# A change to a kernel

A Trainium2 kernel in Tile. Each change is traced through the code before it is run; then its result is given, and at the end why.

## The inputs

From the reference program:

~~~python
D_MODEL = 2048
BATCH = 1
SEQ = 256
DEPTH = 1
LRU_W = D_MODEL // 2
LRU_BLOCKS = 8
LRU_BW = LRU_W // LRU_BLOCKS
CONV_W = 4
LRU_C = 8.0
ATT_DV = 128
ATT_DQK = ATT_DV // 2
ATT_HEADS = (D_MODEL - LRU_W) // ATT_DV
ATT_QK = 2 * ATT_HEADS * ATT_DQK
ATT_V = ATT_HEADS * ATT_DV
MIX_W = LRU_W + ATT_V
IN_W = 2 * LRU_W + 2 * ATT_QK + ATT_V
Q_BLOCK = 128
REL_BUCKETS = 32
REL_MAX_DIST = 128
FFN_HIDDEN = int(math.ceil(8 * D_MODEL / 3 / 256)) * 256
PLE_DIM = 256
LN_EPS = 1e-5
ALPHA = (2 * DEPTH) ** 0.25
BETA = (8 * DEPTH) ** -0.25
kernel_name = "hymba_rglru_diffattn_deepnorm_ple"
_first_inputs = setup_inputs
_narrow_inputs = setup_inputs
~~~

The reference program's inputs, by name, type and shape:

~~~text
x: float32 [1, 256, 2048]
p: float32 [1, 1, 256, 256]
w_in: float32 [1, 2048, 5120]
conv_w: float32 [1, 4, 1024]
conv_b: float32 [1, 1024]
lru_wa: float32 [1, 8, 128, 128]
lru_ba: float32 [1, 8, 128]
lru_wx: float32 [1, 8, 128, 128]
lru_bx: float32 [1, 8, 128]
lru_lambda: float32 [1, 1024]
diff_lq1: float32 [1, 64]
diff_lk1: float32 [1, 64]
diff_lq2: float32 [1, 64]
diff_lk2: float32 [1, 64]
diff_subln_g: float32 [1, 128]
rel_bias: float32 [32, 8]
w_out: float32 [1, 2048, 2048]
ln1_g: float32 [1, 2048]
ln1_b: float32 [1, 2048]
w_ffn_gate: float32 [1, 2048, 5632]
w_ffn_up: float32 [1, 2048, 5632]
w_ffn_down: float32 [1, 5632, 2048]
ln2_g: float32 [1, 2048]
ln2_b: float32 [1, 2048]
w_ple_gate: float32 [1, 2048, 2048]
b_ple_gate: float32 [1, 2048]
w_ple_proj: float32 [1, 256, 2048]
ln3_g: float32 [1, 2048]
ln3_b: float32 [1, 2048]
~~~

## The kernel

This version passes the check below. Parts that the changes do not touch are left out, as marked.

~~~python
import math
from contextlib import ExitStack
import numpy as np
import concourse.bass as bass
import concourse.tile as tile
from concourse import mybir
from concourse._compat import with_exitstack
from concourse.masks import make_identity
F32 = mybir.dt.float32
F32R = mybir.dt.float32r
BF16 = mybir.dt.bfloat16
AF = mybir.ActivationFunctionType
ALU = mybir.AluOpType
AX = mybir.AxisListType
PSUM = bass.MemoryType.PSUM
DRAM = bass.MemoryType.DRAM
P = 128
D = 2048
S = 256
KT = D // P
NB = 8
H = 8
FH = 5632
FT = FH // P
PLE = 256
EPS = 1e-5
ALPHA = 2 ** 0.25
LAM_INIT = 0.8 - 0.6 * math.exp(0.0)
SUB_SCALE = 1.0 - LAM_INIT
NBUCKET = 32
MAXDIST = 128
NEG = -1e37
FPARTS = ((0, 16), (16, 16), (32, 12))
RW = 384
WARM = 8
XCHUNKS = ((0, 1), (1, 1), (2, 2), (4, 2), (6, 2), (8, 2), (10, 2), (12, 2), (14, 2))
FIRST = 3
BUFS = 3
NORM1 = ("H s0 H", "u00 u01", "z00", "z01 H", "t01 t00 s1 x02", "l00", "v10 l01 x11 H u10 t02",
         "y02 z10 H", "u03 v01 t11 z03 L L l02 t03", "v11 u13 l03 z13 L", "t10 y11 v12 v00", "u12 z12",
         "l10 t12 l11 v13 L t13 l12", "L H l13 v03", "v02 L", "H", "P", "r02 r11 E")
NORM2 = ("s0 H", "", "u00 x01 z00 H", "t00 L t01 u02", "y01 x03 l00 H z02", "t02", "s1 l01",
         "L x10 L l02 H L", "x12 u11 t10", "y10 z11 l10", "t12 t11", "l11 y12 H u13 z13",
         "l12 t03 y03 r10", "H P", "l03 L t13 l13", "r01", "L r12 r03")
NSM = 32 + 8 * 4 + 1 + 64
PAIRS = KT // 2
SEVEN = 3
class Stream:
    def __init__(self, nc, pool, srcs, after_load, sevens, by_dma):
        self.by_dma = by_dma
        self.nc, self.pool, self.srcs, self.after_load = nc, pool, srcs, after_load
        self.sevens = sevens
        self.order = [(n, j) for n in range(len(srcs)) for j in range(4 if n in sevens else 2)]
        self.place = {key: i for i, key in enumerate(self.order)}
        self.sums, self.sums_pool = {}, None
        self.loaded = self.released = self.his = self.los = 0
        self.freed = self.seen = 0
        self.w32, self.parts, self.jobs, self.spare = {}, {}, [], []
        self.unit = 0
        self.held = False
    def split(self, hi, lo, src):
        self.nc.scalar.copy(hi, src)
        self.nc.vector.tensor_tensor(lo, src, hi.bitcast(F32), ALU.subtract)
    def new_load(self, w=None):
        w = w if w is not None else self.pool.tile([P, 2048], F32, tag="w32", name="w32", bufs=BUFS)
        self.w32[self.loaded] = w
        self.loaded += 1
        return w
    def new_half(self):
        i = self.his
        if len(self.order) - i <= len(self.spare):
            wh, wl = self.spare[len(self.order) - i - 1]
        else:
            wh = self.pool.tile([P, 1024], F32R, tag="wh", name="wh", bufs=2 * BUFS)
            wl = self.pool.tile([P, 1024], F32R, tag="wl", name="wl", bufs=2 * BUFS)
        self.parts[self.order[i]] = wh, wl
        self.his += 1
        return wh, wl
    def load(self):
        while self.loaded < min(max(self.released, FIRST) + BUFS, len(self.srcs)):
            n = self.loaded
            w = self.new_load()
            if isinstance(self.srcs[n], tuple):
                for i, src in enumerate(self.srcs[n]):
                    dst = w[:, i * 1024:(i + 1) * 1024].rearrange("p (f c) -> p f c", f=4)
                    self.nc.sync.dma_start(dst, src)
            else:
                for c in (slice(0, 1024), slice(1024, 2048)) if n == FIRST else (slice(0, 2048),):
                    self.nc.sync.dma_start(w[:, c], self.srcs[n][:, c])
            if n in self.after_load:
                self.after_load[n]()
    def blocks(self, n):
        return self.w32[n].rearrange("p (g f k c) -> p g f k c", g=2, f=4, k=2)
    def source(self, i):
        n, j = self.order[i]
        if n in self.sevens and j:
            if j == 1:
                return self.blocks(n)[:, 1, :, 1, :], 512
            return self.sums[n][:, (j - 2) * 1024:(j - 1) * 1024], 1024
        return self.w32[n][:, j * 1024:j * 1024 + 1024], 1024
    def shaped(self, t, src, cols):
        return t[:, :cols].rearrange("p (f c) -> p f c", f=4) if cols == 512 else t
    def add_up(self, n, j):
        add = lambda out, a, b: self.nc.vector.tensor_tensor(out, a, b, ALU.add)
        b = self.blocks(n)
        if j == 0:
            self.sums[n] = self.sums_pool.tile([P, 2048], F32, tag="T", name="sums", bufs=2)
        t = self.sums[n].rearrange("p (i f c) -> p i f c", i=4, f=4)
        if j == 0:
            w = self.w32[n]
            diagonal = bass.AP(w.tensor, w.offset, [w.ap[0], [1024 + P, 2], [2 * P, 4], [1, P]])
            add(t[:, 0:2], diagonal, b[:, 1, :, 0, :].unsqueeze(1).broadcast_to([P, 2, 4, P]))
        else:
            t1, t2, t4 = t[:, 0], t[:, 2], t[:, 3]
            add(t2, t1, b[:, 1, :, 1, :])
            add(t4, t2, b[:, 0, :, 1, :])
    def prepare_lo(self):
        n, j = self.order[self.los]
        wh, wl = self.parts[n, j]
        src, cols = self.source(self.los)
        if (n, j) not in self.by_dma:
            wh, wl = (self.shaped(t, src, cols) for t in (wh, wl))
            self.nc.vector.tensor_tensor(wl, src, wh.bitcast(F32), ALU.subtract)
        self.released += j == 1
        self.los += 1
        self.load()
    def prepare_hi(self):
        n, j = self.order[self.his]
        src, cols = self.source(self.his)
        wh, wl = self.new_half()
        self.nc.scalar.copy(self.shaped(wh, src, cols), src)
        if (n, j) in self.by_dma:
            self.nc.scalar.mul(wl, wh.bitcast(F32), -1.0)
            self.nc.gpsimd.dma_start(wl, src, accum_op=ALU.add)
        if n in self.sevens and j < 2:
            self.add_up(n, j)
    def room(self):
        spare = len(self.spare) if len(self.order) - self.his <= len(self.spare) else 0
        return self.his < min(self.seen + 2 * BUFS + spare, len(self.order)) and self.order[self.his][0] < self.loaded
    def prepare(self):
        if self.los < self.his:
            self.prepare_lo()
        self.load()
        if self.room():
            self.prepare_hi()
    def tick(self, prepare=True):
        for job in list(self.jobs):
            job[0] -= 1
            if job[0] <= 0:
                try:
                    job[0] = next(job[1]) or 1
                except StopIteration:
                    self.jobs.remove(job)
        if prepare and not self.held:
            self.prepare()
        self.seen = self.freed
    def start(self, job, wait=1):
        self.jobs.append([wait, job])
    def half(self, n, j):
        i = self.place[n, j]
        while i >= 2 * FIRST and self.los <= i:
            self.prepare()
        return self.parts[n, j]
    def free(self, n=1):
        self.freed += n
    def take(self, n=1):
        self.unit += n
        return self.unit - n
@with_exitstack
def tile_hybrid_layer(ctx: ExitStack, tc: tile.TileContext, t: dict):
    nc = tc.nc
    const = ctx.enter_context(tc.tile_pool(name="const", bufs=1))
    dram = ctx.enter_context(tc.tile_pool(name="dram", bufs=1, space=DRAM))
    wp = ctx.enter_context(tc.tile_pool(name="wp", bufs=1))
    act = ctx.enter_context(tc.tile_pool(name="act", bufs=1))
    pm = ctx.enter_context(tc.tile_pool(name="pm", bufs=4, space=PSUM))
    pa = ctx.enter_context(tc.tile_pool(name="pa", bufs=1, space=PSUM))
    OUT01 = [(blk, kq) for kq in (0, 2, 1, 3) for blk in range(2)]
    srcs = [t["w_a"][b] for b in range(NB)]
    srcs += [t["w_v"][blk, kq] for blk in range(2) for kq in range(4)]
    for h in range(H):
        srcs += [t["w_a"][i + h] for i in (16, 24, 8)]
    srcs += [t["w_out"][blk, kq] for blk, kq in OUT01]
    srcs += [t["w_out"][blk, kq] for blk in (2, 3) for kq in range(4)]
    srcs += [t["w_pp"][u] for u in range(2)]
    sevens, by_dma = set(), set()
    for f0, nf in FPARTS:
        for f in range(f0, f0 + nf, 4):
            sevens.update(range(len(srcs) + PAIRS - SEVEN, len(srcs) + PAIRS))
            by_dma.update((len(srcs) + m, 1) for m in range(PAIRS - SEVEN - 3, PAIRS - SEVEN))
            srcs += [tuple(t[w][f:f + 4, :, 2 * P * j:2 * P * (j + 1)].rearrange("f p c -> p f c")
                           for w in ("w_gate", "w_up")) for j in range(PAIRS)]
        srcs += [t["w_down"][f0 // 4 + kq, blk] for kq in range(nf // 4) for blk in range(2)]
        srcs += [t["w_down"][f0 // 4 + kq, blk] for blk in range(2, 4) for kq in range(nf // 4)]
    srcs += [t["w_pg"][blk, kq] for blk in range(4) for kq in range(4)]
    after_load = {}
    st = Stream(nc, wp, srcs, after_load, sevens, by_dma)
    def bank(name):
        return pm.tile([P, 512], F32, tag="mm", name=name)
    def aux(name):
        return pa.tile([P, 512], F32, tag="aux", name=name, bufs=2)
    def feature_rows(ps, n, xhl, k0, k1):
        for k in range(k0, k1):
            wh, wl = st.half(n, k // 8)
            c = slice((k % 8) * P, (k % 8 + 1) * P)
            nc.tensor.matmul(ps, wh[:, c], xhl[:, k, :], start=(k == 0), stop=False)
            nc.tensor.matmul(ps[:, :S], wl[:, c], xhl[:, k, :S], start=False, stop=(k == KT - 1))
    def feature_major(xhl, name, units=1):
        n = st.take(units)
        pss = [bank(name) for _ in range(units)]
        for q in range(4):
            for u, ps in enumerate(pss):
                feature_rows(ps, n + u, xhl, 4 * q, 4 * q + 4)
                st.free(q % 2)
                st.tick()
        return pss if units > 1 else pss[0]
    def gather(out, ps):
        nc.scalar.copy(out, ps[:, S:])
        yield
        nc.vector.tensor_tensor(out, ps[:, :S], out, ALU.add)
    def token_rows(ps, n, ahl, i, k, h, first, last, cols=slice(0, 512)):
        wh, wl = st.half(n, i // 2)
        c = slice((i % 2) * 512 + cols.start, (i % 2) * 512 + cols.stop)
        ah = ahl[:, k, h * P:(h + 1) * P]
        al = ahl[:, k, S + h * P:S + (h + 1) * P]
        nc.tensor.matmul(ps, ah, wh[:, c], start=first, stop=False)
        nc.tensor.matmul(ps, ah, wl[:, c], start=False, stop=False)
        nc.tensor.matmul(ps, al, wh[:, c], start=False, stop=last)
    def token_major(ps, ahl, kq, first, last):
        n = st.take()
        for i in range(4):
            for h in range(2):
                token_rows(ps[h], n, ahl, i, 4 * kq + i, h, first and i == 0, last and i == 3)
            st.free(i % 2)
            st.tick()
    def token_halves(ps, ahl, kqs, first, last, then=None):
        n = st.take(len(kqs))
        for h in range(2):
            for u, kq in enumerate(kqs):
                for i in range(4):
                    f = first and u == 0 and i == 0
                    e = last and u == len(kqs) - 1 and i == 3
                    token_rows(ps[h], n + u, ahl, i, 4 * kq + i, h, f, e)
                    if i % 2:
                        st.free(h)
                        st.tick()
            if h == 0 and then is not None:
                next(then)
                st.start(then)
    mixer = ExitStack()
    mx = mixer.enter_context(tc.tile_pool(name="mx", bufs=1))
    zero = const.tile([P, 512], BF16, name="zero")
    nc.vector.memset(zero, 0.0)
    wps = bank("wps")
    for i in range(WARM):
        nc.tensor.matmul(wps, zero[:, :P], zero, start=True, stop=True)
    small = const.tile([P, NSM], F32, name="small")
    lq = const.tile([P, 4, 64], F32, name="lq")
    oh = mx.tile([NBUCKET, RW], F32, tag="sc", name="oh", bufs=2)
    rb = mx.tile([NBUCKET, H], F32, name="rb")
    conv_w = small[:, 0:32].rearrange("p (b t) -> p b t", t=4)
    conv_b, lru_ba, lru_bx, lru_lam = (small[:, 32 + 8 * i:40 + 8 * i] for i in range(4))
    ln_cols = {n: small[:, 33 + 32 * n:65 + 32 * n].rearrange("p (a k) -> p a k", k=KT) for n in (1, 2)}
    ident = const.tile([P, P], F32, name="ident")
    make_identity(nc, ident)
    neghalf = const.tile([P, 2], F32, name="neghalf")
    nc.gpsimd.memset(neghalf, -0.5)
    tiny = const.tile([P, 1], F32, name="tiny")
    nc.gpsimd.memset(tiny, 2.0 ** -100)
    xhl = act.tile([P, KT, 2 * S], F32R, tag="B", name="xhl")
    xs = [mx.tile([P, 8, S], F32, tag=g, name="xs") for g in ("xc", "ga")]
    wg = []
    def load_gates():
        wg.append(mx.tile([P, NB, 2 * P], F32, tag="bt", name="wg"))
        nc.sync.dma_start(wg[0], t["lru_w"])
    def load_small():
        nc.sync.dma_start(small, t["small"])
        nc.sync.dma_start(lq, t["lqk"].partition_broadcast(P))
        nc.sync.dma_start(oh, t["onehot"])
        nc.sync.dma_start(rb, t["rel_bias"])
    after_load[FIRST] = load_small
    after_load[FIRST + 2] = load_gates
    w0 = act.tile([P, FIRST, 2048], F32, tag="A", name="w0")
# ... lines 284 to 290 left out
    st.load()
    first = [bank("xr") for _ in range(FIRST)]
    n0 = st.take(FIRST)
    for (k0, n), x in zip(XCHUNKS, x8):
        ks = slice(k0, k0 + n)
        st.split(xhl[:, ks, :S], xhl[:, ks, S:], x)
        for u in range(FIRST):
# ... lines 298 to 300 left out
            st.split(wh[:, cw], wl[:, cw], w32[u][:, c])
        for u, ps in enumerate(first):
            feature_rows(ps, n0 + u, xhl, k0, k0 + n)
            if (k0 + n) % 8 == 0:
                st.free()
            if k0 + n > 8:
                st.tick(prepare=False)
    st.los = 2 * FIRST
    st.released = FIRST
    g08 = const.tile([P, 1], F32, name="g08")
    sp = const.tile([P, 8, NB], F32, name="sp")
    sp4, spm8 = sp[:, 5, :], sp[:, 6, :]
    lt = const.tile([P, 2, 64], F32, name="lt")
    ls = const.tile([P, 4], F32, name="ls")
    neglam = ls[:, 3:4]
    def small_values():
# ... lines 317 to 322 left out
        yield
        nc.vector.tensor_scalar(g08, small[:, 64:65], SUB_SCALE, None, ALU.mult)
        nc.vector.tensor_tensor(ls[:, 2:3], ls[:, 1:2], ls[:, 0:1], ALU.subtract)
        nc.vector.tensor_scalar(neglam, ls[:, 2:3], LAM_INIT, None, ALU.subtract)
        nc.vector.tensor_scalar(s, e, 2.0, None, ALU.add)
        nc.vector.reciprocal(s, s)
        yield
        nc.vector.tensor_tensor(s, s, e, ALU.mult)
        nc.vector.tensor_tensor(s2, s, s, ALU.mult)
        nc.vector.tensor_scalar(pz, s2, 1.0 / 17, None, ALU.mult)
        for d in (15, 13, 11, 9, 7, 5, 3):
            if d in (13, 9, 5):
# ... lines 335 to 340 left out
        yield
        nc.vector.tensor_scalar(sp4, q, 4.0, None, ALU.mult)
        nc.vector.tensor_scalar(spm8, q, -8.0, None, ALU.mult)
    st.start(small_values(), 2)
    rv = mx.tile([H, RW], F32, tag="sc", name="rv", bufs=2)
    rd = dram.tile([H, P, RW], F32, name="rd")
    rd1 = dram.tile([H, RW], F32, name="rd1")
    def relative_bias():
        rps = aux("rps")
        nc.tensor.matmul(rps[:H, :RW], rb, oh, start=True, stop=True)
        yield
        nc.vector.tensor_copy(rv[:, :S], rps[:H, :S])
        nc.vector.memset(rv[:, S:], NEG)
        nc.gpsimd.dma_start(rd1, rv)
        nc.gpsimd.dma_start(rd, rd1.unsqueeze(1).broadcast_to([H, P, RW]))
    xc = mx.tile([P, NB, S], F32, tag="xc", name="xc")
    ga = mx.tile([P, NB, S], F32, tag="ga", name="ga")
    th = mx.tile([P, NB, S], F32, name="th")
    def lru_gates():
        whl = act.tile([P, 2, NB, 2 * P], F32R, tag="A", name="whl")
        for b in range(NB):
# ... lines 362 to 368 left out
            yhl = mx.tile([P, 2, S], F32R, tag="yhl", name="yhl", bufs=2)
# ... lines 370 to 375 left out
    def lru_gate(b, y, yhl, whl):
# ... lines 377 to 384 left out
        gx = mx.tile([P, S], F32, tag="gl", name="gx", bufs=2)
# ... lines 386 to 415 left out
    v = mx.tile([P, 2, H * P], F32, name="v")
    def keep_values(blk, ps):
        for h in range(2):
            nc.scalar.copy(v[:, h, blk * 512:(blk + 1) * 512], ps[h])
            yield
    bt = None
    for blk in range(2):
        ps = [bank("vps") for _ in range(2)]
        for kq in range(4):
# ... lines 425 to 427 left out
            if blk == 1 and kq == 0:
                bt = mx.tile([P, H, S], F32, tag="bt", name="bt")
                nc.gpsimd.dma_start(bt, bass.AP(rd.tensor, 127, [[RW - 1, P], [P * RW, H], [1, S]]))
        st.start(keep_values(blk, ps))
    mhl = act.tile([P, KT, 2 * S], F32R, tag="A", name="mhl")
    def lru_out(b, ps):
        yg = mx.tile([P, S], F32, tag="yg", name="yg", bufs=2)
        yield from gather(yg, ps)
        yield
        g = mx.tile([P, S], F32, tag="gl", name="gl", bufs=2)
# ... lines 438 to 450 left out
    SEG = ((0, 0, P), (1, P, S))
    khl = mx.tile([P, 2, 2, S], F32R, name="khl")
# ... lines 453 to 456 left out
    def attention(h, qps, kps):
        qT = mx.tile([P, S], F32, tag="qT", name="qT")
        qhl = mx.tile([P, 2, S], F32R, tag="yhl", name="qhl", bufs=2)
# ... lines 460 to 465 left out
        kT = mx.tile([P, S], F32, tag="kT", name="kT")
# ... lines 467 to 475 left out
        sps = pa.tile([P, 2, 512], F32, tag="sc", name="sps")
# ... lines 477 to 484 left out
        sc = mx.tile([P, 2, P + S], F32, tag="sc", name="sc", bufs=2)
        sm = mx.tile([P, 3, 4], F32, tag="st", name="sm", bufs=2)
# ... lines 487 to 499 left out
        at = mx.tile([P, P + S], F32, tag="at", name="at", bufs=2)
# ... lines 501 to 511 left out
        aT = mx.tile([P, 3, P], F32, tag="aT", name="aT")
# ... lines 513 to 520 left out
        o = mx.tile([P, 2, P], F32, tag="o", name="o", bufs=2)
        rs = mx.tile([P, 2], F32, tag="rs", name="rs", bufs=2)
# ... lines 523 to 542 left out
        st.start(attention(h, qps, lambda kps=kps: kps[0]))
# ... lines 544 to 551 left out
    late = ctx.enter_context(tc.tile_pool(name="late", bufs=1))
    z = late.tile([P, 2, D], F32, name="z")
# ... lines 554 to 556 left out
    def load_gb(n):
        gb = late.tile([P, 2, D], F32, tag="gb", name="gb")
        nc.gpsimd.dma_start(gb[:, 0, :], t[f"ln{n}_g"].partition_broadcast(P))
        nc.gpsimd.dma_start(gb[:, 1, :], t[f"ln{n}_b"].partition_broadcast(P))
        return gb[:, 0, :], gb[:, 1, :]
    def tmp(name):
        return late.tile([P, 512], F32, tag="tmp", name=name, bufs=7)
    def new_stats():
        return late.tile([P, 2, 5, 6], F32, tag="stats", name="stats", bufs=2)
    def norm_scale(stats, h, n=4):
        mv = late.tile([P, 5], F32, tag="mv", name="mv", bufs=2)
        nc.vector.bn_aggr(mv[:, 0:2], stats[:, h, 0:n])
        nc.gpsimd.tensor_scalar(mv[:, 2:3], mv[:, 1:2], 1.0, EPS, ALU.mult, ALU.add)
        nc.gpsimd.tensor_tensor(mv[:, 3:4], mv[:, 2:3], neghalf[:, 0:1], ALU.pow)
        nc.gpsimd.tensor_scalar(mv[:, 4:5], mv[:, 0:1], mv[:, 3:4], -1.0, ALU.mult, ALU.mult)
        return mv[:, 0:1], mv[:, 3:4], mv[:, 4:5]
    def norm_apply(h, blks, mv, gb):
        mu, rstd, _ = mv
        us = []
        for blk in blks:
            c = slice(blk * 512, (blk + 1) * 512)
            us.append(tmp("u"))
            nc.vector.scalar_tensor_tensor(us[-1], z[:, h, c], mu, gb[0][:, c], ALU.subtract, ALU.mult)
        for blk, u in zip(blks, us):
            c = slice(blk * 512, (blk + 1) * 512)
            nc.vector.scalar_tensor_tensor(z[:, h, c], u, rstd, gb[1][:, c], ALU.mult, ALU.add)
    def residual(h, blk, ps, scale, stats=None):
        c = slice(blk * 512, (blk + 1) * 512)
        if scale:
            nc.vector.scalar_tensor_tensor(z[:, h, c], z[:, h, c], ALPHA, ps, ALU.mult, ALU.add)
        else:
            nc.vector.tensor_tensor(z[:, h, c], z[:, h, c], ps, ALU.add)
        if stats is not None:
            nc.vector.bn_stats(stats[:, h, blk, :], z[:, h, c])
    def residuals(blk, ps, scale, stats=None):
        for h in range(2):
            residual(h, blk, ps[h], scale, stats)
            yield
    def norm_to(script, xhl, pss, scale, stats, gb, cols, then=None):
        mvs, us, tps = {}, {}, {}
        st.held = True
        def step(what, h, b):
            mu, rstd, nmr = mvs.get(h, (None, None, None))
            c = slice(b * 512, (b + 1) * 512)
            ks = slice(b * 4, b * 4 + 4)
            hi, lo = (xhl[:, ks, i + h * P:i + h * P + P] for i in (0, S))
            if what == "s":
                residual(h, 3, pss[h], scale, stats)
                mvs[h] = norm_scale(stats, h)
            elif what == "u":
                us[h, b] = tmp("u")
                nc.vector.scalar_tensor_tensor(us[h, b], z[:, h, c], mu, gb[0][:, c], ALU.subtract, ALU.mult)
            elif what == "z":
                nc.vector.scalar_tensor_tensor(z[:, h, c], us[h, b], rstd, gb[1][:, c], ALU.mult, ALU.add)
            elif what == "x":
                nc.scalar.activation(z[:, h, c], z[:, h, c], AF.Identity, bias=nmr, scale=rstd)
                us[h, b] = None
            elif what == "t":
                tp = aux("tp")
                for i in range(4):
                    k = b * 4 + i
                    nc.tensor.transpose(tp[:, i * P:(i + 1) * P], z[:, h, k * P:(k + 1) * P], ident)
                tps[h, b] = tp.rearrange("p (a b) -> p a b", b=P)
                if us[h, b] is not None:
                    nc.scalar.copy(hi, tps[h, b])
            elif what == "y":
                y = tmp("y").rearrange("p (a b) -> p a b", b=P)
                for i, k in enumerate(range(b * 4, b * 4 + 4)):
                    nc.scalar.activation(y[:, i, :], tps[h, b][:, i, :], AF.Identity,
                                         bias=cols[:, 1, k:k + 1], scale=cols[:, 0, k:k + 1])
                tps[h, b] = y
                nc.scalar.copy(hi, y)
            elif what == "l":
                nc.vector.tensor_tensor(lo, tps[h, b], hi.bitcast(F32), ALU.subtract)
            elif what == "v":
                nc.scalar.copy(ev[h][:, c], inputs[b][h])
            elif what == "r":
                nc.vector.tensor_tensor(z[:, h, c], z[:, h, c], gb[0][:, c], ALU.mult)
                nc.vector.tensor_tensor(z[:, h, c], z[:, h, c], gb[1][:, c], ALU.add)
        for tick in script:
            for a in tick.split():
                if a == "H":
                    st.prepare_hi()
                elif a == "L":
                    st.prepare_lo()
                elif a == "P":
                    st.held = False
                elif a == "E":
                    for h in range(2):
                        nc.gpsimd.dma_start(evd[h], ev[h])
                else:
                    step(a[0], int(a[1]), int(a[2:] or 0))
            yield
        st.held = False
        if then is not None:
            yield from then()
    gb = load_gb(1)
    stats = new_stats()
# ... lines 655 to 657 left out
    phl = late.tile([P, 2, 2 * S], F32R, name="phl")
    p32 = tmp("p32").rearrange("p (a b) -> p a b", b=S)
    nc.gpsimd.dma_start(p32, t["pT"])
    ev = [late.tile([P, D], F32, tag="T", name="ev", bufs=2) for _ in range(2)]
    evd = dram.tile([2, P, D], F32, name="evd")
    st.sums_pool = late
# ... lines 664 to 669 left out
    def ple_unit():
        n = st.take()
        for j in range(2):
            if j == 0:
                ps = [bank("eps") for _ in range(2)]
            else:
                both = pa.tile([P, 2, 512], F32, tag="sc", name="eps")
                ps = [both[:, h, :] for h in range(2)]
            inputs.append(ps)
            for k in range(2):
                for h in range(2):
                    token_rows(ps[h], n, phl, 2 * j + k, k, h, k == 0, k == 1)
                st.free(k)
                st.tick()
    x1 = act.tile([P, KT, 2 * S], F32R, tag="B", name="x1")
    xsum = []
    def sums_of_x1():
        xsum.append(late.tile([P, SEVEN, 4, 2, P], F32R, tag="gb", name="xsum"))
        work = act.tile([P, 2 * SEVEN * 512], F32, tag="A", name="work")
        x, sums = work[:, :SEVEN * 512], work[:, SEVEN * 512:]
        ks = slice(KT - 2 * SEVEN, KT)
        nc.vector.tensor_tensor(x.rearrange("p (k s) -> p k s", s=S), x1[:, ks, :S].bitcast(F32),
                                x1[:, ks, S:].bitcast(F32), ALU.add)
        yield
        a11, a21, a12, a22 = (x.rearrange("p (m i c) -> p m i c", i=4, c=P)[:, :, i, :] for i in range(4))
        s1, s3, s2, s4 = (sums.rearrange("p (m i c) -> p m i c", i=4, c=P)[:, :, i, :] for i in range(4))
        nc.vector.tensor_tensor(s1, a22, a21, ALU.subtract)
        nc.vector.tensor_tensor(s3, a11, a21, ALU.subtract)
        yield
        nc.vector.scalar_tensor_tensor(s2, s1, -1.0, a11, ALU.mult, ALU.subtract)
        nc.vector.tensor_tensor(s4, a12, s2, ALU.add)
        yield
        sums = sums.rearrange("p (n c) -> p n c", c=P)
        hi, lo = (xsum[0].rearrange("p m i a c -> p (m i) a c")[:, :, a, :] for a in range(2))
        nc.scalar.copy(hi, sums)
        yield
        nc.vector.tensor_tensor(lo, sums, hi.bitcast(F32), ALU.subtract)
    ps = [bank("ops") for _ in range(2)]
    for kq in range(2):
        token_major(ps, mhl, kq, kq == 0, False)
    token_halves(ps, mhl, (2, 3), False, True, norm_to(NORM1, x1, ps, True, stats, gb, ln_cols[1], sums_of_x1))
    for u in range(2):
        ple_unit()
    stats = new_stats()
    def product(ps, a, w, first, last):
        out = ps.rearrange("p (f c) -> p f c", c=P)
        nc.tensor.matmul(out, a[0], w[0], start=first, stop=False)
        nc.tensor.matmul(out, a[0], w[1], start=False, stop=False)
        nc.tensor.matmul(out, a[1], w[0], start=False, stop=last)
    def operand(n, j, i):
        parts = st.half(n, j)
        if n in st.sevens and j:
            return [w[:, i * 512:(i + 1) * 512].rearrange("p (f c) -> p f c", c=P) for w in parts]
        return [w.rearrange("p (f k c) -> p f k c", f=4, k=2)[:, :, i, :] for w in parts]
    def gate_up(hT, i0):
        n0 = st.take(PAIRS)
        q = [[bank("gu") for _ in range(2)] for _ in range(2)]
        for m in range(PAIRS - SEVEN):
            for g in range(2):
                for h in range(2):
                    for i in range(2):
                        k = 2 * m + i
                        a = [x1[:, k, o + h * P:o + (h + 1) * P] for o in (0, S)]
                        product(q[h][g], a, operand(n0 + m, g, i), m + i == 0,
                                g * h * i == 1 and m == PAIRS - SEVEN - 1)
                    st.free(h)
                    st.tick()
        pp = [aux("p1"), aux("p6")]
        both = pa.tile([P, 2, 512], F32, tag="sc", name="p57")
        p1, p6, p5, p7 = pp[0], pp[1], both[:, 0, :], both[:, 1, :]
        for m in range(PAIRS - SEVEN, PAIRS):
            n, first, last = n0 + m, m == PAIRS - SEVEN, m == PAIRS - 1
            def x(h, i):
                return [x1[:, 2 * m + i, o + h * P:o + (h + 1) * P] for o in (0, S)]
            def sx(i):
                return [xsum[0][:, m - PAIRS + SEVEN, i, a, :] for a in range(2)]
            product(q[0][0], x(0, 1), operand(n, 0, 1), False, last)
            product(p1, x(0, 0), operand(n, 0, 0), first, last)
            if last:
                if hT is None:
                    hT = act.tile([P, KT, 2 * S], F32R, tag="A", name="hT")
                st.start(finish(hT, i0, q, p1, p6, p5, p7))
            st.free()
            st.tick()
            product(q[0][1], sx(3), operand(n, 1, 0), False, last)
            st.free()
            product(p5, sx(0), operand(n, 2, 0), first, last)
            st.tick()
            product(p7, sx(1), operand(n, 2, 1), first, last)
            st.free()
            product(q[1][0], x(1, 1), operand(n, 3, 1), False, last)
            st.tick()
            product(p6, sx(2), operand(n, 3, 0), first, last)
            st.free()
            st.tick()
        return hT
    def finish(hT, i0, q, p1, p6, p5, p7):
        add = lambda out, a, b, op=ALU.add: nc.vector.tensor_tensor(out, a, b, op)
        yield
        g0 = tmp("g0")
        nc.scalar.copy(g0, q[0][0])
        yield
        u0, u1 = tmp("u0"), tmp("u1")
        nc.scalar.copy(u0, q[0][1])
        add(g0, p1, g0)
        nc.scalar.copy(u1, q[1][1])
        yield
        g1, u2, u3 = tmp("g1"), tmp("u2"), tmp("u3")
        nc.scalar.copy(g1, q[1][0])
        nc.scalar.copy(u2, p6)
        yield
        add(u2, p1, u2)
        nc.scalar.activation(g0, g0, AF.Silu)
        yield
        add(u3, p7, u2)
        yield
        add(u2, p5, u2)
        add(g1, g1, u3)
        yield
        add(u3, p5, u3)
        nc.scalar.activation(g1, g1, AF.Silu)
        yield
        add(u0, u0, u2, ALU.subtract)
        yield
        add(u1, u1, u3, ALU.subtract)
        add(g0, g0, u0, ALU.mult)
        yield
        add(g1, g1, u1, ALU.mult)
        yield 3
        for h, g in enumerate((g0, g1)):
            tp = aux("tp")
            for i in range(4):
                nc.tensor.transpose(tp[:, i * P:(i + 1) * P], g[:, i * P:(i + 1) * P], ident)
            yield
            tp = tp.rearrange("p (a b) -> p a b", b=P)
            hi, lo = (hT[:, i0:i0 + 4, o + h * P:o + (h + 1) * P] for o in (0, S))
            nc.scalar.copy(hi, tp)
            yield
            nc.vector.tensor_tensor(lo, tp, hi.bitcast(F32), ALU.subtract)
    for part, (f0, nf) in enumerate(FPARTS):
        hT = None
        for i0 in range(0, nf, 4):
            hT = gate_up(hT, i0)
        nq = nf // 4
        end = part == len(FPARTS) - 1
        if end:
            gb = load_gb(2)
        two = [[bank("dps") for _ in range(2)] for _ in range(2)]
        for kq in range(nq):
            for blk in range(2):
                token_major(two[blk], hT, kq, kq == 0, kq == nq - 1)
        for blk in range(4):
            if blk < 2:
                st.start(residuals(blk, two[blk], part == 0, stats if end else None), 1 + 2 * blk)
                continue
            ps = [bank("dps") for _ in range(2)]
            if end and blk == 3:
                x2 = act.tile([P, KT, 2 * S], F32R, tag="B", name="x2")
                token_major(ps, hT, 0, True, False)
                token_halves(ps, hT, (1, 2), False, True, norm_to(NORM2, x2, ps, False, stats, gb, ln_cols[2]))
                continue
            for kq in range(nq):
                token_major(ps, hT, kq, kq == 0, kq == nq - 1)
            st.start(residuals(blk, ps, part == 0, stats if end else None))
    ev = [late.tile([P, D], F32, tag="T", name="ev", bufs=2) for _ in range(2)]
    for h in range(2):
        nc.gpsimd.dma_start(ev[h], evd[h])
    stats3 = new_stats()
    spare = act.tile([P, 2, 2, 1024], F32R, tag="A", name="spare")
    st.spare = [(spare[:, j, 0, :], spare[:, j, 1, :]) for j in range(2)]
    def load_pb(blk):
        pb = tmp("pb")
        nc.gpsimd.dma_start(pb, t["b_ple"][blk * 512:(blk + 1) * 512].partition_broadcast(P))
        return pb
    def gated(h, blk, ps, pb, cols=slice(0, 512), stat=None):
        c = slice(blk * 512 + cols.start, blk * 512 + cols.stop)
        n = cols.stop - cols.start
        g = tmp("pg")[:, :n]
        nc.vector.tensor_tensor(g, ps[:, :n], pb[:, cols], ALU.add)
        nc.scalar.activation(g, g, AF.Sigmoid)
        yield
        nc.vector.tensor_tensor(g, g, ev[h][:, c], ALU.mult)
        nc.vector.scalar_tensor_tensor(z[:, h, c], z[:, h, c], ALPHA, g, ALU.mult, ALU.add)
        nc.vector.bn_stats(stats3[:, h, blk if stat is None else stat, :], z[:, h, c])
    def both_gated(blk, ps, pb):
        for h in range(2):
            yield from gated(h, blk, ps[h], pb)
    pb = load_pb(0)
    ps = [bank("gps") for _ in range(2)]
# ... lines 859 to 871 left out
    n = st.take(4)
    def last_rows(u, h, i, p=None):
        if h == 0:
            token_rows(ps0, n + u, x2, i, 4 * u + i, 0, u + i == 0, u * 4 + i == 15)
        else:
            token_rows(ps1[p][:, :S], n + u, x2, i, 4 * u + i, 1, u + i == 0, u * 4 + i == 15,
                       slice(p * S, (p + 1) * S))
    def store(h, blk):
        c = slice(blk * 512, (blk + 1) * 512)
        nc.sync.dma_start(t["out"][h * P:(h + 1) * P, c], z[:, h, c])
    def finish_first():
        yield from gated(0, 3, ps0, pb)
        mv = norm_scale(stats3, 0)
        for blk in (0, 2):
            yield
            norm_apply(0, (blk, blk + 1), mv, gb3)
            store(0, blk)
            store(0, blk + 1)
    for u in range(4):
        for i in range(4):
            last_rows(u, 0, i)
            if i % 2:
                st.tick()
    st.start(finish_first())
    for p in range(2):
        for u in range(4):
            for i in range(4):
                last_rows(u, 1, i, p)
            st.tick()
        st.start(gated(1, 3, ps1[p], pb, slice(p * S, (p + 1) * S), 3 + p))
    while st.jobs:
        st.tick()
    mv = norm_scale(stats3, 1, 5)
    for blk in (0, 2):
# ... lines 906 to 908 left out
def _buckets():
    half = NBUCKET // 2
    b = []
    for n in range(S):
        if n < half:
            b.append(n)
        else:
            big = half + int(math.log(n / half) / math.log(MAXDIST / half) * (NBUCKET - half) + 1e-9)
            b.append(min(big, NBUCKET - 1))
    return b
def _onehot():
    oh = np.zeros((NBUCKET, RW), np.float32)
    for n, b in enumerate(_buckets()):
        oh[b, 255 - n] = 1.0
    return oh
def _stationary(w):
    f = w.shape[1] // P
    return w.reshape(KT, P, f, P).transpose(2, 1, 0, 3).reshape(f, P, KT * P)
def _moving(w):
    r, c = w.shape[0] // 512, w.shape[1] // 512
    return w.reshape(r, 4, P, c, 512).transpose(3, 0, 2, 1, 4).reshape(c, r, P, 2048)
def _channels(a):
    a = a.reshape(-1, NB, P)
    return a.transpose(2, 1, 0).reshape(P, -1)
def _layout(i):
    f = {k: np.asarray(v) for k, v in i.items()}
    x = f["x"][0]
    w_in = f["w_in"][0]
    a = {}
    a["xT"] = x.T.reshape(KT, P, S).transpose(1, 0, 2)
    a["x"] = x.reshape(2, P, D).transpose(1, 0, 2)
    a["pT"] = f["p"][0, 0].T.reshape(2, P, S).transpose(1, 0, 2)
    a["w_a"] = _stationary(w_in[:, :4096])
    a["w_v"] = _moving(w_in[:, 4096:])
    a["w_out"] = _moving(f["w_out"][0])
    a["w_gate"] = _stationary(f["w_ffn_gate"][0])
    a["w_up"] = _stationary(f["w_ffn_up"][0])
    a["w_down"] = _moving(f["w_ffn_down"][0]).transpose(1, 0, 2, 3)
    a["w_pg"] = _moving(f["w_ple_gate"][0])
    a["w_pp"] = f["w_ple_proj"][0].reshape(2, P, 2, 2, 512).transpose(2, 1, 3, 0, 4).reshape(2, P, 2048)
    a["small"] = np.concatenate(
        [_channels(f["conv_w"][0]), _channels(f["conv_b"][0]), f["lru_ba"][0].T, f["lru_bx"][0].T,
         _channels(f["lru_lambda"][0]), f["diff_subln_g"][0][:, None]]
        + [f[n][0].reshape(KT, P).T for n in ("ln1_g", "ln1_b", "ln2_g", "ln2_b")], axis=1)
    a["lru_w"] = np.concatenate([f["lru_wa"][0], f["lru_wx"][0]], axis=2).transpose(1, 0, 2)
    a["lqk"] = np.stack([f["diff_lq1"][0], f["diff_lq2"][0], f["diff_lk1"][0], f["diff_lk2"][0]])
# ... lines 955 to 959 left out
    a["b_ple"] = f["b_ple_gate"][0]
    return {k: np.ascontiguousarray(v) for k, v in a.items()}
def kernel(**inputs):
    import concourse.bacc as _bacc
    from concourse.bass_utils import run_bass_kernel_spmd as _run
    nc = _bacc.Bacc("TRN2", target_bir_lowering=False, num_devices=1)
    arrays = {f"in_{k}": v for k, v in _layout(inputs).items()}
    t = {k[3:]: nc.dram_tensor(k, v.shape, mybir.dt.from_np(v.dtype), kind="ExternalInput").ap()
         for k, v in arrays.items()}
    t["out"] = nc.dram_tensor("out_h", (S, D), F32, kind="ExternalOutput").ap()
# ... lines 970 to 975 left out
~~~

## The check

Each version is built for the chip and then run in the instruction-level simulator with its race detector on. The run must end, and the outputs must be finite and agree with the reference within bounds. A version can fail by a data race, a semaphore race, a deadlock, NaN or inf, wrong values, a read of memory that it has not written, or a refusal by the build. The simulator fills memory that was never written with NaN and refuses most reads of bytes that still belong to an earlier tile. Tile gives a tile its slot at its first write; tiles of one tag take their slots in the order in which the code first writes them, while other ready work may be reordered; a deadlock over slots is found when the kernel is built.

## Change 1, to the kernel above

~~~diff
--- before.py
+++ after.py
@@ -45,6 +45,8 @@
 NSM = 32 + 8 * 4 + 1 + 64
 PAIRS = KT // 2
 SEVEN = 3
+ORDER = (("S", 5), ("N", 0), ("S", 6), ("N", 1), ("S", 7), ("N", 2), ("N", 3), ("N", 4))
+ORDER0 = (("N", 0), ("N", 1), ("N", 2), ("N", 3), ("S", 5), ("N", 4), ("S", 6), ("N", 7))
 class Stream:
     def __init__(self, nc, pool, srcs, after_load, sevens, by_dma):
         self.by_dma = by_dma
@@ -186,10 +188,13 @@
     sevens, by_dma = set(), set()
     for f0, nf in FPARTS:
         for f in range(f0, f0 + nf, 4):
-            sevens.update(range(len(srcs) + PAIRS - SEVEN, len(srcs) + PAIRS))
-            by_dma.update((len(srcs) + m, 1) for m in range(PAIRS - SEVEN - 3, PAIRS - SEVEN))
-            srcs += [tuple(t[w][f:f + 4, :, 2 * P * j:2 * P * (j + 1)].rearrange("f p c -> p f c")
-                           for w in ("w_gate", "w_up")) for j in range(PAIRS)]
+            for i, (kind, j) in enumerate(ORDER if f else ORDER0):
+                if kind == "S":
+                    sevens.add(len(srcs))
+                elif f and i in (1, 3):
+                    by_dma.update(((len(srcs), 0), (len(srcs), 1)))
+                srcs.append(tuple(t[w][f:f + 4, :, 2 * P * j:2 * P * (j + 1)].rearrange("f p c -> p f c")
+                                  for w in ("w_gate", "w_up")))
         srcs += [t["w_down"][f0 // 4 + kq, blk] for kq in range(nf // 4) for blk in range(2)]
         srcs += [t["w_down"][f0 // 4 + kq, blk] for blk in range(2, 4) for kq in range(nf // 4)]
     srcs += [t["w_pg"][blk, kq] for blk in range(4) for kq in range(4)]
@@ -721,85 +726,92 @@
         if n in st.sevens and j:
             return [w[:, i * 512:(i + 1) * 512].rearrange("p (f c) -> p f c", c=P) for w in parts]
         return [w.rearrange("p (f k c) -> p f k c", f=4, k=2)[:, :, i, :] for w in parts]
-    def gate_up(hT, i0):
+    def gate_up(i0, order, before):
         n0 = st.take(PAIRS)
         q = [[bank("gu") for _ in range(2)] for _ in range(2)]
-        for m in range(PAIRS - SEVEN):
-            for g in range(2):
-                for h in range(2):
-                    for i in range(2):
-                        k = 2 * m + i
-                        a = [x1[:, k, o + h * P:o + (h + 1) * P] for o in (0, S)]
-                        product(q[h][g], a, operand(n0 + m, g, i), m + i == 0,
-                                g * h * i == 1 and m == PAIRS - SEVEN - 1)
-                    st.free(h)
-                    st.tick()
         pp = [aux("p1"), aux("p6")]
         both = pa.tile([P, 2, 512], F32, tag="sc", name="p57")
         p1, p6, p5, p7 = pp[0], pp[1], both[:, 0, :], both[:, 1, :]
-        for m in range(PAIRS - SEVEN, PAIRS):
-            n, first, last = n0 + m, m == PAIRS - SEVEN, m == PAIRS - 1
+        kinds = [kind for kind, _ in order]
+        first_s, last_s = kinds.index("S"), PAIRS - 1 - kinds[::-1].index("S")
+        sums = {}
+        for pos, (kind, m) in enumerate(order):
+            n, first, last = n0 + pos, pos == first_s, pos == last_s
+            if kind == "N":
+                for g in range(2):
+                    for h in range(2):
+                        for i in range(2):
+                            a = [x1[:, 2 * m + i, o + h * P:o + (h + 1) * P] for o in (0, S)]
+                            product(q[h][g], a, operand(n, g, i), pos + i == 0 or (pos == 1 and first_s == 0 and
+                                    (h, g) == (1, 1) and i == 0), pos == PAIRS - 1 and i == 1)
+                        if pos == PAIRS - 1 and g + h == 0:
+                            st.start(combine(q, sums))
+                        st.free(h)
+                        st.tick()
+                continue
             def x(h, i):
                 return [x1[:, 2 * m + i, o + h * P:o + (h + 1) * P] for o in (0, S)]
             def sx(i):
                 return [xsum[0][:, m - PAIRS + SEVEN, i, a, :] for a in range(2)]
-            product(q[0][0], x(0, 1), operand(n, 0, 1), False, last)
+            product(q[0][0], x(0, 1), operand(n, 0, 1), pos == 0, False)
             product(p1, x(0, 0), operand(n, 0, 0), first, last)
-            if last:
-                if hT is None:
-                    hT = act.tile([P, KT, 2 * S], F32R, tag="A", name="hT")
-                st.start(finish(hT, i0, q, p1, p6, p5, p7))
             st.free()
             st.tick()
-            product(q[0][1], sx(3), operand(n, 1, 0), False, last)
+            product(q[0][1], sx(3), operand(n, 1, 0), pos == 0, False)
             st.free()
             product(p5, sx(0), operand(n, 2, 0), first, last)
             st.tick()
             product(p7, sx(1), operand(n, 2, 1), first, last)
             st.free()
-            product(q[1][0], x(1, 1), operand(n, 3, 1), False, last)
+            product(q[1][0], x(1, 1), operand(n, 3, 1), pos == 0, False)
             st.tick()
             product(p6, sx(2), operand(n, 3, 0), first, last)
+            if last:
+                st.start(add_products(sums, p1, p6, p5, p7, before))
             st.free()
             st.tick()
-        return hT
-    def finish(hT, i0, q, p1, p6, p5, p7):
-        add = lambda out, a, b, op=ALU.add: nc.vector.tensor_tensor(out, a, b, op)
-        yield
-        g0 = tmp("g0")
+        return lambda hT: transposed(hT, i0, sums)
+    def add(out, a, b, op=ALU.add):
+        nc.vector.tensor_tensor(out, a, b, op)
+    def add_products(sums, p1, p6, p5, p7, before):
+        c1, u2, u3, u4 = (sums.setdefault(i, tmp(i)) for i in ("c1", "u2", "u3", "u4"))
+        nc.scalar.copy(c1, p1)
+        yield
+        add(u2, p6, c1)
+        yield
+        add(u3, p7, u2)
+        yield
+        add(u2, p5, u2)
+        yield
+        add(u4, p5, u3)
+        if before is not None:
+            yield 2
+            yield from before
+    def combine(q, sums):
+        g0, g1, u0 = (sums.setdefault(i, tmp(i)) for i in ("g0", "g1", "u0"))
+        u1 = sums["u4"]
         nc.scalar.copy(g0, q[0][0])
         yield
-        u0, u1 = tmp("u0"), tmp("u1")
+        nc.scalar.copy(g1, q[1][0])
+        add(g0, g0, sums["c1"])
+        yield
         nc.scalar.copy(u0, q[0][1])
-        add(g0, p1, g0)
-        nc.scalar.copy(u1, q[1][1])
-        yield
-        g1, u2, u3 = tmp("g1"), tmp("u2"), tmp("u3")
-        nc.scalar.copy(g1, q[1][0])
-        nc.scalar.copy(u2, p6)
-        yield
-        add(u2, p1, u2)
+        add(g1, g1, sums["u3"])
+        yield
+        add(u1, q[1][1], u1, ALU.subtract)
         nc.scalar.activation(g0, g0, AF.Silu)
         yield
-        add(u3, p7, u2)
-        yield
-        add(u2, p5, u2)
-        add(g1, g1, u3)
-        yield
-        add(u3, p5, u3)
+        add(u0, u0, sums["u2"], ALU.subtract)
         nc.scalar.activation(g1, g1, AF.Silu)
         yield
-        add(u0, u0, u2, ALU.subtract)
-        yield
-        add(u1, u1, u3, ALU.subtract)
         add(g0, g0, u0, ALU.mult)
         yield
         add(g1, g1, u1, ALU.mult)
-        yield 3
-        for h, g in enumerate((g0, g1)):
+    def transposed(hT, i0, sums):
+        for h, g in enumerate(("g0", "g1")):
             tp = aux("tp")
             for i in range(4):
-                nc.tensor.transpose(tp[:, i * P:(i + 1) * P], g[:, i * P:(i + 1) * P], ident)
+                nc.tensor.transpose(tp[:, i * P:(i + 1) * P], sums[g][:, i * P:(i + 1) * P], ident)
             yield
             tp = tp.rearrange("p (a b) -> p a b", b=P)
             hi, lo = (hT[:, i0:i0 + 4, o + h * P:o + (h + 1) * P] for o in (0, S))
@@ -807,9 +819,12 @@
             yield
             nc.vector.tensor_tensor(lo, tp, hi.bitcast(F32), ALU.subtract)
     for part, (f0, nf) in enumerate(FPARTS):
-        hT = None
+        before = None
         for i0 in range(0, nf, 4):
-            hT = gate_up(hT, i0)
+            if i0 == 4:
+                hT = act.tile([P, KT, 2 * S], F32R, tag="A", name="hT")
+            before = gate_up(i0, ORDER if f0 + i0 else ORDER0, before and before(hT))
+        st.start(before(hT), 6)
         nq = nf // 4
         end = part == len(FPARTS) - 1
         if end:
~~~

### Trace

1. Hunks in order.
 - Constants `ORDER` and `ORDER0` are added: pair orders of kind S (seven products) or N (plain).
 - The `srcs` loop appends pairs in that order, and `sevens` and `by_dma` follow. Tags `w32`, `wh`, `wl`, and `sums` on tag `T`.
 - `gate_up` is rewritten. It touches four `mm` banks, two `aux` banks, two `sc` banks and the start/stop flags.
 - `finish` becomes `add_products`, `combine` and `transposed`. Seven `tmp` tiles, `aux` `tp`, and `hT`.
 - The part loop creates `hT` at `i0 == 4`, hands `before` on, and starts the last one with wait 6.

2. Does each stream index meet the pair the consumer expects? `srcs` picks `ORDER if f else ORDER0` with f global; the call uses `f0 + i0`, the same number. `sevens.add(len(srcs))` precedes the append, so it names that unit. Each list holds pairs 0..7 once. S pairs are 5, 6, 7 (ORDER0: 5, 6), so `m - PAIRS + SEVEN` is 0..2, inside `xsum`. In ORDER0 pair 7 is N and its `xsum` entry is simply unused. Indices agree.

3. Half accounting. An N unit frees via `st.free(h)` at h=1, once per g: 2, matching two halves. An S unit calls `st.free()` four times, after (n,0), (n,1), (n,2) and (n,3), each behind the last product using that half. `his < seen + 6` therefore reuses a `wh` slot only after its readers are issued. Can `half` spin forever? At p5, `seen` is at least base+1, so `his` may reach base+7, past index base+2. `released` still rises at j==1, so loads advance. No spin.

4. `by_dma` now holds (n,0) and (n,1) of positions 1 and 3 in ORDER, both N. `prepare_hi` writes `wl` by `scalar.mul(wl, ..., -1.0)` and then an accumulating `gpsimd.dma_start`; `source` gives the 1024-column slice for either j. `prepare_lo` skips the subtract but still counts `released`. The Trainium skill's DMA page says accumulate must be issued from GpSimd, and it is. Waits between the mul, the DMA and the matmul follow from tracked tiles. Legal.

5. Start flags. ORDER0: pos 0 is N, `pos + i == 0` starts all four q banks; its S units pass `pos == 0` as False. ORDER: pos 0 is S5 and starts q[0][0], q[0][1], q[1][0]. Who starts q[1][1]? At pos 1, `first_s == 0` and `(h, g) == (1, 1) and i == 0` is True exactly there; the other three get False. p banks start at `first_s` (0 or 4) and stop at `last_s` (4 or 6). As the Trainium skill's PSUM page has it, `first_mm` clears a whole bank on the quadrants written; every group here owns its bank. q stops at pos 7, i 1, N in both lists. Each group has one start and one stop.

6. `mm` slots. Entering the first `gate_up`, NORM1 has run entries 1 to 12 (4 ticks in `token_halves`, 8 in `ple_unit`). First writes are q00, q10, q01, q11. Tick 2, after q10, runs entry 14, `v02`, before q11 needs that `inputs[2]` bank. Fine.
 After a down phase, residuals of blk 3 remain pending. S5 writes q00, then tick 1 reads residual h0; then q01 and p5, then tick 2 reads h1; then q10, and q11 in pos 1. The first two q take blk 2's banks, already read, and q10 follows both residuals. Between groups, `combine` reads q00, q10, q01, q11 on the four ticks of pos 7, each just after that bank's last product, since the loop visits q[h][g] in that order. No cycle.

7. Job order in ORDER. `add_products` starts at the end of S7: t1 c1, t2 u2, t3 u3, t4 u2, t5 u4, then `yield 2`, so t7 transposes h0, t8 hi, t9 lo and h1 transposes, t10 hi, t11 lo. `combine` begins at t10; all its sums exist.
 ORDER0 is tighter: S6 at pos 6, so c1 at its last tick. Pos 7 tick a: u2, g0 copy. Tick b: u3, then g1 copy and `add(g0, g0, sums["c1"])`. Tick c: `add(u2, p5, u2)`, then u0 copy and `add(g1, g1, sums["u3"])`. Tick d: `add(u4, p5, u3)`, then `add(u1, q[1][1], u1, ALU.subtract)`. Could combine run first and read an unwritten u4? `tick` walks `self.jobs` in start order and `add_products` was started earlier, so u4 is written first. Tick d is the narrowest point and holds.

8. Algebra. Formerly g0 = q00+p1, u2 = p1+p6, u3 = p7+u2, u2 += p5, g1 = q10+u3, u3 += p5, u0 = q01−u2, u1 = q11−u3. Now c1 = p1, u2 = p6+c1, u3 = p7+u2 before `add(u2, p5, u2)`, u4 = p5+u3, u1 = q11−u4. Identical. Every DVE add has at most one PSUM input, so the PSUM page's zero-read trap for two is avoided.

9. `tmp`, seven slots. A group uses c1, u2, u3, u4, g0, g1, u0: seven. When the next group's c1..u4 are written, only the former g0 and g1 remain unread: six live. The next g0 is written at t10, after the transposes at t7 and t9. g0' still follows g0's last reader. No deadlock.

10. `aux` and `sc`. p1 is read at c1 and in no later place; p6 at u2; then tp at t7 and t9, with reads done by t11, before the next p1 at pos 0. p57 is last read at u4, t5 or tick d, before the next p5. In the first group the NORM1 `tp` readers end at entry 13, tick 1, far ahead of S5.

11. `xsum` and `T`. NORM1 ends at tick 4 of `gate_up`; `sums_of_x1` runs at ticks 5 to 9. ORDER0's first S is pos 4, after tick 16, so `xsum[0]` is written. Is `ev` on tag `T` finished before the first `sums`? S5's first half is base+8; at tick 4 `his` cannot exceed base+7, and `E` is issued at tick 4 before that tick's prepare. In ORDER, lo trails hi by about one half, so a third `sums` comes after the first is consumed at (n,3). Closed by `his < min(self.seen + 2 * BUFS ...`.

12. `hT`. At i0=0 `before` is None; at 4 `hT` exists before `before(hT)` is evaluated. Its first write comes in group two, after `work` on tag `A` is read, and in later parts after the old `hT` readers are issued. The final `st.start(before(hT), 6)`: combine ends at down tick 3, transposes run at 6, lo of h1 at 10. The last group's rows are needed at kq = nq−1: tick 25 for nq=4, tick 17 for nq=3. Written before read.

13. Weighing. No step left a fault. The riskiest access is combine's read of u4 in ORDER0 at tick d, closed by `for job in list(self.jobs)` in start order. The omitted lines do not bear on the new accesses. The forecast is that the version passes; remaining doubt lies in slot scheduling inside the builder.

Verdict before the run: it passes the check (chance of passing: 86 in 100).

### Result

The version passed the check. It also gave the right result on a Trainium2 chip.

## Why change 1 passed

A near version read memory that it had not written, or went out of bounds:

~~~text
RuntimeError: Attempt to read data for sbuf tensor xsum_3544 (id: 463) accessed memory that's potentially conflicting with
  - gb_2924 (line 563, id: 379)
~~~

From that version to this one:

~~~diff
--- before.py
+++ after.py
@@ -47,5 +47,5 @@
 SEVEN = 3
 ORDER = (("S", 5), ("N", 0), ("S", 6), ("N", 1), ("S", 7), ("N", 2), ("N", 3), ("N", 4))
-ORDER0 = (("N", 0), ("N", 1), ("S", 5), ("N", 2), ("S", 6), ("N", 3), ("N", 4), ("N", 7))
+ORDER0 = (("N", 0), ("N", 1), ("N", 2), ("N", 3), ("S", 5), ("N", 4), ("S", 6), ("N", 7))
 class Stream:
     def __init__(self, nc, pool, srcs, after_load, sevens, by_dma):
~~~

The likeliest break is `xsum`. It shares tag `gb` with the norm's gain and bias tile, and only the job `sums_of_x1` fills it, one segment per tick.

Entry 1 of `NORM1` runs by `next(then)`, entries 2 to 13 on the 4 ticks of `token_halves` and the 8 of `ple_unit`. Entries 14 to 18 take ticks 1 to 5 of the first `gate_up`, and `sums_of_x1` takes ticks 6 to 10: `nc.scalar.copy(hi, sums)` at tick 9, the subtract into `lo` at tick 10.

The printed `ORDER0` puts the first S pair at position 4, after 4 × 4 = 16 ticks. Its first read, `sx(3)`, is issued after tick 17, so both parts are written.

The near version puts S5 at position 2, after 8 ticks. Its `sx(3)` follows tick 9: `hi` is written, `lo` is not. Those bytes still belong to the earlier tile, which fits the message naming `xsum` against `gb`.

The rule, from the code and the message: a read must follow, in issue order, the tick whose job writes those bytes, because Tile can only order a read behind a write already issued.

The trace in hindsight. The forecast was right. Step 11 decided it, by placing the first S after tick 16 and `xsum` before that.

Step 11 is false in its ticks. "NORM1 ends at tick 4" and "`E` is issued at tick 4": the value is tick 5. "runs at ticks 5 to 9": the value is 6 to 10. The conclusions survive: at tick 5 `seen` is base+2, so half base+8 still has no room, and `E` runs before that tick's prepare.

Step 11's "lo trails hi by about one half" is given without argument, but the room test it cites suffices: half base+12 needs `seen` at base+7 or more, and `half` returns a half only once its lo part is prepared. Steps 6 and 10 number the entries of `NORM1` from 0, so their entries 13 and 14 are entries 14 and 15 above. The pass settles the doubt about slot scheduling in the builder.

To carry over. When a change moves a consumer earlier in a tick-driven schedule, count the tick of the last segment that fills its operand, both hi and lo parts, and check that the first read is issued after it.
